# A change to a kernel

A Trainium2 kernel in raw Bass for eight cores. Each change is traced through the code before it is run; then its result is given, and at the end why.

## The inputs

From the reference program:

~~~python
D_MODEL = 1024
BATCH = 16
SEQ = 256
DEPTH = 4
DEC_BATCH = 8
DEC_SEQ = 1024
PAST_LEN = 256
GRID_W = 64
A_W = D_MODEL // 2
NA_HEADS = 8
NA_DH = (D_MODEL // 2) // NA_HEADS
NA_W = NA_HEADS * NA_DH
KH_MAX = 8
KW = 16
QB = 16
KB = QB + KW
POOL_W = D_MODEL // 2
POOL_WINDOWS = (2, 4, 8, 16)
N_POOL_GROUPS = 4
POOL_G = POOL_W // N_POOL_GROUPS
MLA_HEADS = 8
NOPE = 64
ROPE = 32
QK_DIM = NOPE + ROPE
V_DIM = 64
Q_LORA = 384
KV_LORA = 256
ROPE_BASE = 10000.0
MLP_HIDDEN = 4 * D_MODEL
N_EVEN = (DEPTH + 1) // 2
N_ODD = DEPTH // 2
Q_BLOCK = 128
DENSE_KEY_LIMIT = 1024
NEG_INF = -1e30
EPS = 1e-6
kernel_name = "hybrid_dit_prefix_ctx_step"
def setup_inputs(seed: int = 0) -> dict:
    key = jax.random.key(seed)
    ks = jax.random.split(key, 32)
    f32 = jnp.float32
    def nrm(k, shape, scale=1.0):
        return jax.random.normal(k, shape, f32) * scale
    def gain(k, shape):
        return 1.0 + 0.1 * jax.random.normal(k, shape, f32)
    D = D_MODEL
    even_in = 3 * A_W + 3 * NA_W
    odd_in = POOL_W + Q_LORA + KV_LORA + ROPE
    return {
        "x_prompt": nrm(ks[0], (BATCH, SEQ, D)),
        "x_sample": nrm(ks[1], (DEC_BATCH, DEC_SEQ, D)),
        "cache_na_k": nrm(ks[2], (DEC_BATCH, N_EVEN, PAST_LEN, NA_HEADS, NA_DH)),
        "cache_na_v": nrm(ks[3], (DEC_BATCH, N_EVEN, PAST_LEN, NA_HEADS, NA_DH)),
        "cache_mla_ckv": nrm(ks[4], (DEC_BATCH, N_ODD, PAST_LEN, KV_LORA)),
        "cache_mla_kpe": nrm(ks[5], (DEC_BATCH, N_ODD, PAST_LEN, ROPE)),
        "c": nrm(ks[6], (DEC_BATCH, D)),
        "c_ctx": nrm(ks[7], (D,)),
        "ada_w": nrm(ks[8], (DEPTH, D, 6 * D), 0.5 * D ** -0.5),
        "ada_b": nrm(ks[9], (DEPTH, 6 * D), 0.02),
        "norm1_g": gain(ks[10], (DEPTH, D)),
        "norm2_g": gain(ks[11], (DEPTH, D)),
        "mlp_w1": nrm(ks[12], (DEPTH, D, MLP_HIDDEN), D ** -0.5),
        "mlp_w2": nrm(ks[13], (DEPTH, MLP_HIDDEN, D), MLP_HIDDEN ** -0.5),
        "even_w_in": nrm(ks[14], (N_EVEN, D, even_in), D ** -0.5),
        "even_conv_w": nrm(ks[15], (N_EVEN, 3, A_W), 3 ** -0.5),
        "na_q_norm": gain(ks[16], (N_EVEN, NA_DH)),
        "na_k_norm": gain(ks[17], (N_EVEN, NA_DH)),
        "na_rpb": nrm(ks[18], (N_EVEN, NA_HEADS, 2 * KH_MAX - 1, 2 * KW - 1), 0.1),
        "even_w_out": nrm(ks[19], (N_EVEN, A_W + NA_W, D), (A_W + NA_W) ** -0.5),
        "odd_w_in": nrm(ks[20], (N_ODD, D, odd_in), D ** -0.5),
        "pool_w": nrm(ks[21], (N_ODD, N_POOL_GROUPS, POOL_G, POOL_G), POOL_G ** -0.5),
        "pool_scale": gain(ks[22], (N_ODD, POOL_W)),
        "q_a_norm": gain(ks[23], (N_ODD, Q_LORA)),
        "w_q_b": nrm(ks[24], (N_ODD, Q_LORA, MLA_HEADS * QK_DIM), Q_LORA ** -0.5),
        "kv_a_norm": gain(ks[25], (N_ODD, KV_LORA)),
        "w_kv_b": nrm(ks[26], (N_ODD, KV_LORA, MLA_HEADS * (NOPE + V_DIM)), KV_LORA ** -0.5),
        "mla_q_norm": gain(ks[27], (N_ODD, QK_DIM)),
        "mla_k_norm": gain(ks[28], (N_ODD, QK_DIM)),
        "odd_w_out": nrm(ks[29], (N_ODD, POOL_W + MLA_HEADS * V_DIM, D), (POOL_W + MLA_HEADS * V_DIM) ** -0.5),
    }
~~~

## The kernel

This version passes the check below. Parts that the changes do not touch are left out, as marked.

~~~python
from contextlib import ExitStack
import numpy as np
import concourse.bass as bass
import concourse.mybir as mybir
from concourse.bass_utils import run_bass_kernel_spmd
F32 = mybir.dt.float32
BF16 = mybir.dt.bfloat16
AF = mybir.ActivationFunctionType
ALU = mybir.AluOpType
AXX = mybir.AxisListType.X
NCORES = 8
D = 1024
# ... lines 13 to 15 left out
COST = dict(pe=0.0, act=0.62, dve=0.72, pool=1.1, sp=0.1)
class Book:
# ... lines 18 to 25 left out
    def done(self, name, *signal):
        self.total[name] = self.total.get(name, 0) + 1
        self.at[signal] = (name, self.total[name])
        self.by[signal] = self.step
        self.cost[self.step] = self.cost.get(self.step, 0.0) + COST[self.step[0]]
        return self.handle(name), 1
    def columns(self, n):
        self.cost[self.step] = self.cost.get(self.step, 0.0) + max(n / 2400.0 + 0.0025, 0.03)
    def landed(self, name, *signal, mb=1.0):
        self.total[name] = self.total.get(name, 0) + 16
        self.at[signal] = (name, self.total[name])
        self.by[signal] = self.step
        self.cost[self.step] = self.cost.get(self.step, 0.0) + (0.55 if self.step[0] == "pool" else 0.1)
        self.load[signal] = mb
        return self.handle(name), 16
    def after(self, engine, *signals):
        need = {}
        for s in signals:
            if s is None or self.counted is None:
                continue
            self.needs.setdefault(self.step, set()).add(s)
            name, v = self.counted[s]
            if v > self.seen.get((engine, name), 0):
                self.seen[engine, name] = need[name] = v
        return [(self.handle(name), v) for name, v in need.items()]
# ... lines 51 to 54 left out
    def take(self, what, *freed):
        slot = min(range(self.n), key=lambda k: self.until[k])
        self.i += 1
        before, self.freed[slot] = self.freed[slot], freed
        self.until[slot] = max([self.over.get(x, 0.0) for x in freed if x] + [0.001 * self.i])
        self.place[what] = slot
        return slot, before
    def of(self, what):
        return self.place[what] if what in self.place else self.placed.get(what, 0)
# ... lines 64 to 67 left out
        before, self.freed[b] = self.freed[b], freed
# ... lines 69 to 71 left out
    def take(self, zone, until, what, *freed):
        return self.hold(min(zone, key=lambda b: self.until[b]), until, what, *freed)
    def of(self, what):
        return self.place[what] if what in self.place else self.placed.get(what, 0)
# ... lines 76 to 94 left out
def later(book, due):
    due = {s: due.get(s, k) for s, k in book.planned.items()}
    for _ in range(60):
# ... lines 98 to 106 left out
def schedule(book, early):
# ... lines 108 to 110 left out
    over, start, clock, queue = {}, {}, dict(pe=0.0, act=0.0, dve=0.0, pool=0.0, sp=0.0), [0.0]
# ... lines 112 to 129 left out
    while any(heads.values()):
# ... lines 131 to 164 left out
GP = Group("P", [0], 4, [(0, 2), (2, 2)])
GS = Group("S", [1, 2], 8, [(0, 8)])
CPK = (("c", 16), ("adab", 192), ("n1g", 32), ("n2g", 32), ("convw", 24), ("gqna", 2), ("gkna", 2), ("pscale", 8),
       ("qag", 6), ("kvag", 4), ("gqn", 2), ("gkn", 2), ("gqr", 64), ("gkr", 64))
CPN = sum(n for _, n in CPK)
# ... lines 170 to 224 left out
def lay(T, span, steps):
    t0, t1 = span
    whole = sum(c for _, c in steps)
# ... lines 228 to 241 left out
def even_heads_S(l, cost_conv):
    steps = []
    for j in range(4):
        slots = [("cx" if n < 2 else "cb", j + 1, n, k) for n in range(3) for k in range(2)] if cost_conv and j < 3 else []
        for hf in range(2):
            for n, u in enumerate(UNITS[hf]):
                steps.append((("h", "S", l, j, hf, n), unit_cost(u)))
                if slots and n % 2 == 1:
                    kind, jj, w, k = slots.pop(0)
# ... lines 251 to 253 left out
def plan():
    T = {}
    st = []
    for G, w, k in ((GP, 0, 0), (GP, 1, 0), (GS, 0, 0), (GS, 1, 0), (GP, 2, 0), (GS, 0, 1), (GS, 1, 1), (GS, 2, 0)):
# ... lines 258 to 264 left out
        for G in (GP, GS):
            for k in range(G.nb):
                st += [(("cx", G.name, 0, j, k, w), MM) for w in range(2)]
        for G in (GP, GS):
# ... lines 269 to 282 left out
    for G, key in ((GP, "aP"), (GS, "aS")):
# ... lines 284 to 295 left out
    for l in (1, 3):
        for G, key in ((GP, "aP"), (GS, "aS")):
            n, S = G.name, G.name == "S"
            st = []
            def kvb(kb, nt):
                return [(("kn", n, l, kb, j), 1.2 if nt == 4 else 0.7) for j in range(4)] + \
# ... lines 302 to 319 left out
        for G, key in ((GP, "mP"), (GS, "mS")):
# ... lines 321 to 337 left out
        for G in (GP, GS):
# ... lines 339 to 372 left out
                    add("WC", ("wb", own, l, jp), ("even_w_in", l // 2, 8 + jp * 3), T["cb", fi, l, 2 * jp, 0, 2],
                        T["cb", g, l, 2 * jp + 1, nb - 1, 2] + 2, ("cb", g, l, 2 * jp + 1, nb - 1, 2))
    free = {"WC": [0.0] * N_WC, "WB": [0.0] * N_WB, "WA": [0.0] * 8}
    held = {k: [None] * len(v) for k, v in free.items()}
    loads, slot = [], {}
    for t0, res, what, src, t1, freed, ncol in sorted(use, key=lambda u: u[0]):
        room = 6 if what[0] == "ada" and res == "WA" and what[2] >= 8 else len(free[res])
        s = min(range(room), key=lambda x: free[res][x])
        due = max(t0 - (30.0 if what[:2] == ("ada", 0) else LEAD), free[res][s] + 0.3)
        loads.append((due, res, s, what, src, held[res][s], ncol))
        slot[what] = (res, s)
        free[res][s], held[res][s] = max(t1, due), freed
    loads.sort(key=lambda x: x[0])
    return loads, slot
ROUNDS, EARLY = 3, 10.0
SZ, BZ, PZ, JZ = 19008, 13056, 4608, 14592
ARENA_W = SZ + PZ
WA_AT = (4096, 5120, 9984, 11008, 12032, 13056, 6144, 7168)
WB_AT = 8960
def build(depth=4):
    return built()[0]
def built(rounds=ROUNDS, early=EARLY):
    T = plan()
    counted, placed, base, due, over = None, None, {}, {}, {}
    for n in range(rounds + 1):
        for _ in range(12):
            nc, book, rings = program(T, counted, placed, due, over)
            places = {k: r.place for k, r in rings.items()}
            same = counted == book.at and placed == places
            counted, placed, was = book.at, places, due
            due = later(book, base)
            if same and was == due:
                break
        print("round", n, "passes", _ + 1, same)
        if n < rounds:
            base, over = schedule(book, early)
            due = base
            print("scheduled", max(base.values()))
    return nc, book, rings
def program(T, counted, placed, due, over):
    nc = bass.Bass("TRN2", target_bir_lowering=False)
    loads, slot = tiles(T)
    def din(name, shape):
        return nc.dram_tensor(name, list(shape), F32, kind="ExternalInput").ap()
    def dout(name, shape):
        return nc.dram_tensor(name, list(shape), F32, kind="ExternalOutput").ap()
    xin = din("xin", (128, 3, 4096))
    cpk = din("cpk", (128, CPN))
    src = dict(ada_w=din("ada_w", (4, 24, 128, 2048)), mlp_w1=din("mlp_w1", (4, 16, 128, 2048)),
               mlp_w2=din("mlp_w2", (4, 16, 128, 2048)), even_w_in=din("even_w_in", (2, 12, 128, 2048)),
               even_w_out=din("even_w_out", (2, 4, 128, 2048)), odd_w_in=din("odd_w_in", (2, 4, 128, 2048)),
# ... lines 424 to 437 left out
    nak_out = dout("nak_out", (2, 512, 512))
    nav_out = dout("nav_out", (2, 512, 512))
    ckv_out = dout("ckv_out", (2, 256, 512))
    kpe_out = dout("kpe_out", (2, 512, 32))
    with ExitStack() as st:
        book = Book(nc, st, counted, due)
        done, landed, after = book.done, book.landed, book.after
        def sb(name, shape, dt=F32):
            return st.enter_context(nc.sbuf_tensor(name, list(shape), dt))
# ... lines 447 to 460 left out
        RS = sb("RS", (128, 2, 512))
        SQn = sb("SQn", (128, 2, 512), BF16)
        SQ = sb("SQ", (128, 2, 512), BF16)
        NT = sb("NT", (128, 2, 512))
        SM = sb("SM", (128, 4, 8))
# ... lines 466 to 469 left out
        def ring(name, n):
            rings[name] = Ring(n, (placed or {}).get(name, {}), over)
            return rings[name]
        banks = rings["banks"] = Banks((placed or {}).get("banks", {}), over)
        rSQn, rSQ, rRN, rRS, rNT, rSM = ring("SQn", 2), ring("SQ", 2), ring("RN", 1), ring("RS", 2), ring("NT", 2), ring("SM", 4)
        def view(lo, shape, dt=F32):
# ... lines 476 to 486 left out
        def slots(lo, n, shape, dt=F32):
            w = 1
            for s in shape[1:]:
                w *= s
            w = w if dt == F32 else (w + 1) // 2
            return [view(lo + k * w, shape, dt) for k in range(n)]
        WSLOT = dict(WC=[WC[:, s, :].rearrange("p (k c) -> p k c", k=8) for s in range(N_WC)],
                     WA=[view(lo, (128, 8, 256), BF16) for lo in WA_AT],
                     WB=slots(WB_AT, N_WB, (128, 8, 256), BF16))
# ... lines 496 to 525 left out
        def mlp_mem(G, l):
            m = Mem()
            lo = 0 if G.name == "S" else SZ
            m.hid = slots(lo, 2, (128, 8, G.n), BF16)
            n = 3 if G.name == "S" else 2
            m.msk = slots(lo + 8 * G.n, n, (128, 512), BF16)
            m.rmsk = ring("msk%s%d" % (G.name, l), n)
            return m
        def values(m, V):
            m.V = V
            m.vpair = lambda vt: V[:, vt * 4:vt * 4 + 4, :].rearrange("p j (s e) -> p j s e", e=64)[:, :, 0:3:2, :]
            m.vo = lambda vt, h: V[:, vt * 4 + h // 2, (h % 2) * 64:(h % 2) * 64 + 128]
        def even_mem(G, l):
            m, n = Mem(), G.name
            S = n == "S"
            lo = 0 if S else SZ
            m.q, m.k, m.aT = slots(lo, 3, (128, 4, G.n), BF16)
            lo = 6 * G.n if S else (JZ if l == 0 else BZ)
            nv = G.nt + (2 if S else 0)
            values(m, view(lo, (128, nv * 4, 192), BF16))
            lo += nv * 384
            m.cg, m.ub = slots(lo, 2, (128, G.n))
            lo += 2 * G.n
            if S:
                m.kc = view(lo, (128, 4, 256), BF16)
# ... lines 551 to 556 stand in the diff
                m.tt, m.rtt = slots(lo + 960, 2, (128, 4, 960), BF16), ring("tt%d" % l, 2)
            m.att = m.q
            return m
        def odd_mem(G, l):
            m, n = Mem(), G.name
            S = n == "S"
            nk = (256 if S else 0) + G.n
            lo = 0 if S else SZ
            m.KT = view(lo, (96, 8, nk), BF16)
            m.QT = view(lo + 4 * nk, (96, 8, G.n), BF16)
            lo += 4 * nk + 4 * G.n
            if not S:
                m.wk = view(lo, (128, 2, 512), BF16)
                lo = BZ
            nv = nk // 128
            values(m, view(lo, (128, nv * 4, 192), BF16))
            lo += nv * 384
            z1 = lo
            if S:
                m.wk = view(lo, (128, 2, 512), BF16)
                lo += 512
            m.wq = view(lo, (128, 3, 768), BF16)
            m.wv = view(lo + 1152, (128, 2, 512), BF16)
# ... lines 580 to 582 left out
            m.qt, m.rqt = slots(lo + 1280, 2, (128, 8, 96), BF16), ring("qt%s%d" % (n, l), 2)
            m.kp, m.rkp = slots(lo + 2048, 2, (128, 192), BF16), ring("kp%s%d" % (n, l), 2)
            m.sqq, m.rsqq = slots(lo + 2240, 2, (128, 384), BF16), ring("sqq%s%d" % (n, l), 2)
# ... lines 586 to 597 left out
            m.Pr, m.rPr = slots(lo + 1536, k, (128, 1024 if S else 512), BF16), ring("Pr%s%d" % (n, l), k)
# ... lines 599 to 603 left out
        AM = {(G.name, l): (odd_mem if l % 2 else even_mem)(G, l) for G in (GP, GS) for l in range(DEPTH)}
# ... lines 605 to 611 left out
        tms = slots(0, 8, (128, 512))
# ... lines 613 to 642 left out
        def free_V(G, l):
            if l == 0:
                return [("ada", 0, 7)] if G is GS else []
            if G is GS:
                return [("mf", "S", l - 1, 1, 7), ("epv", l, 3, 1)]
            return [("osv", l - 1, 7, 9)]
        def free_conv(G, l):
            return free_V(G, l) if l or G is GP else [("ada", 0, 19)]
# ... lines 651 to 667 left out
        def tensor(pe):
# ... lines 669 to 733 left out
            def out_proj(G, l):
                g, m = G.name, AM[G.name, l]
                lo, hi = (m.pool, m.att) if l % 2 else (m.aT, m.att)
                for k in range(G.nb):
                    for n in range(8):
# ... lines 739 to 745 left out
                        wt, sl = tile("wo", g, l, n // 2), slice(k * 512, (k + 1) * 512)
                        for kc in range(8):
                            i = mm(bank(b), wt[:, kc, n % 2 * 128:n % 2 * 128 + 128], lo[:, kc, sl] if kc < 4 else hi[:, kc - 4, sl], kc == 0, kc == 7)
                        i.then_inc(*done("attention output in PSUM", *lab))
            def qk_groups(G, l):
                for which, k, j in qk_order(G, l):
# ... lines 752 to 760 left out
                    i.then_inc(*done("queries and keys in PSUM", *lab))
# ... lines 762 to 769 left out
            def v_groups(G, l):
                own = "PS" if l == 0 else G.name
                for vt in range(G.nt):
                    yield T["v", G.name, l, vt]
                    lab = ("v", G.name, l, vt)
                    b, before = banks.take(ATT, T["v", G.name, l, vt] + 3.2, lab, ("V",) + lab[1:], ("vo",) + lab[1:] if G.name == "P" else None)
# ... lines 776 to 782 left out
                    i.then_inc(*done("values in PSUM", *lab))
# ... lines 784 to 811 left out
            def even_P_scores(l):
                m = AM["P", l]
                for j in range(4):
                    for s in range(2):
                        yield T["h", "P", l, j, s]
                        lab = (l, j, s)
                        sc, before = pair_banks(j * 2 + s, T["h", "P", l, j, s] + 2.0, ("eps",) + lab, ("epx",) + lab)
                        for w in after("pe", *before, ("qkn", "P", l, 0, 0, j), ("qkc", l, j)):
# ... lines 820 to 824 left out
                        i.then_inc(*done("scores in PSUM", "eps", *lab))
            def even_P_sums(l):
                m = AM["P", l]
                for j in range(4):
                    for s in range(2):
# ... lines 830 to 836 left out
                        p = m.Pr[m.rPr.of(("epx", l, j, s))]
                        for a in range(2):
                            for c in range(2):
                                i = mm(bank(4 + a)[:, s * 256:(s + 1) * 256], m.vo(s * 2 + c, 2 * j + a),
# ... lines 841 to 864 left out
            def even_S_sums(l):
                m = AM["S", l]
                for j in range(4):
                    for hf in range(2):
                        for n, (kind, rg, b) in enumerate(UNITS[hf]):
# ... lines 870 to 879 left out
                            p = m.Pr[m.rPr.of(("esx",) + lab)]
                            for a in range(2):
                                if kind == "c":
                                    i = mm(bank(4 + a), m.vo(vt, 2 * j + a), p[:, a * 512:(a + 1) * 512], n == 0, False, True)
                                else:
                                    c, r0, r1, u, i0 = rg
                                    av = bank(4 + a).rearrange("p (r x) -> p r x", x=64)
                                    i = mm(av[:, r0 - 8 * hf:r1 - 8 * hf, b * 24:b * 24 + 40], m.vo(vt, 2 * j + a),
                                           p[:, a * 512:a * 512 + (r1 - r0) * 40].rearrange("p (r x) -> p r x", x=40), False, n == 7, True)
                            i.then_inc(*done("attention sums in PSUM", "esv", *lab))
            def latents(G, l):
                g, S = G.name, G.name == "S"
                for k in range(G.nb):
                    hb = blk(G.tbs[k])
                    for kind, n in (("lk", 2), ("lq", 3)):
                        for c in range(n):
                            if kind == "lq" and c == 0:
# ... lines 897 to 906 left out
                                i.then_inc(*done("rotary keys in PSUM", *lab))
# ... lines 908 to 932 left out
            def key_groups(G, l):
                g, m = G.name, AM[G.name, l]
                for kb in ((0, 1, 2) if g == "S" else (0,)):
                    ncol = 256 if g == "S" and kb == 0 else 512
                    nt = ncol // 128
                    for j in range(4):
                        yield T["kn", g, l, kb, j]
                        lab = ("kn", g, l, kb, j)
                        b, before = banks.take(ATT, T["kn", g, l, kb, j] + 2.4, lab, ("knq",) + lab[1:], ("knK", g, l, kb, 2 * j), ("knK", g, l, kb, 2 * j + 1))
# ... lines 942 to 945 left out
                        i.then_inc(*done("keys in PSUM", *lab))
                    for t in range(nt):
# ... lines 948 to 954 left out
                        i.then_inc(*done("values in PSUM", *lab))
            def key_sums(G, l):
                g = G.name
                for kb in ((0, 1, 2) if g == "S" else (0,)):
                    nt = 2 if g == "S" and kb == 0 else 4
                    for j in range(4):
                        yield T["kn", g, l, kb, j] + LAG["ks"]
                        before = ()
                        if j == 0:
                            b, before = banks.take(ATT, T["kn", g, l, kb, 3] + LAG["kr"] + 0.6, ("kst", g, l, kb), ("rk", g, l, kb))
# ... lines 965 to 978 left out
                    i.then_inc(*done("turned keys in PSUM", "kT", g, l, kb))
# ... lines 980 to 1063 left out
            def odd_S_sums(l):
                m = AM["S", l]
                for h in range(8):
                    for c in range(10):
# ... lines 1068 to 1074 left out
                        p = m.Pr[m.rPr.of(("osx", l, h, c))]
                        for u in range(2):
                            i = mm(bank(4 + u), m.vo(c, h), p[:, u * 512:(u + 1) * 512], c == 0, c == 9, True)
# ... lines 1078 to 1090 left out
            def odd_P_sums(l):
                m = AM["P", l]
                for h in range(8):
                    for s in range(2):
# ... lines 1095 to 1100 left out
                        p = m.Pr[m.rPr.of(("opx", l, h, s))]
                        for c in range(2):
                            i = mm(bank(4 + h % 2)[:, s * 256:(s + 1) * 256], m.vo(2 * s + c, h), p[:, c * 256:(c + 1) * 256], c == 0, c == 1, True)
# ... lines 1104 to 1138 left out
        def scalar(act):
# ... lines 1140 to 1144 left out
            def rstd(name, what, npsum, need, inv_n, freed):
                s, before = (rRN if what[0] == "rstd" else rRS).take(what, freed)
                o = RT[:, :] if what[0] == "rstd" else RS[:, s, :]
                for w in after("act", *before, need, ("eps",)):
# ... lines 1149 to 1168 left out
            def norm_shifts(G, l, which, k):
# ... lines 1170 to 1173 left out
                for kc in range(8):
# ... lines 1175 to 1182 left out
                    else:
                        tm = NT[:, rNT.of(("tm",) + N + (kc,)), :]
# ... lines 1185 to 1223 left out
            def v_copies(G, l):
                g, m = G.name, AM[G.name, l]
                for vt in range(G.nt):
# ... lines 1227 to 1229 left out
                    for w in after("act", ("vo", g, l, vt) if G is GP else ("v", g, l, vt), *free_V(G, l)):
                        act.wait_ge(*w)
                    act.activation(out=m.vpair(vt), in_=psum("v", g, l, vt).rearrange("p (j s e) -> p j s e", j=4, s=2), func=AF.Copy).then_inc(
                        *done("values by ACT", "V", g, l, vt))
            def conv_copies(G, l, j):
                g, m, i = G.name, AM[G.name, l], l // 2
                for k in range(G.nb):
                    yield T["cx", g, l, j, k, 0] + MM + 0.2
                    sl = slice(k * 512, (k + 1) * 512)
                    o, x = m.cg[:, sl], psum("cx", g, l, j, k, 0)
                    need = [("aT", g, l, k, j - 1)] if j else free_conv(G, l)
                    for w in after("act", ("cx", g, l, j, k, 0), *need):
                        act.wait_ge(*w)
                    act.activation(out=rows(o) if G is GS else o, in_=grid(x) if G is GS else x, func=AF.Copy).then_inc(
                        *done("conv copies", "cg", g, l, j, k))
                yield T["cx", g, l, j, G.nb - 1, 1] + MM + 1.3
                for w in after("act", *[("ub", g, l, j, k) for k in range(G.nb)]):
                    act.wait_ge(*w)
                act.activation(out=m.cg[:, :], in_=m.ub[:, :], func=AF.Copy, scale=cw[:, i, 1, j:j + 1]).then_inc(*done("conv centre", "cw", g, l, j))
            def even_P_exps(l):
                m = AM["P", l]
                for j in range(4):
                    for s in range(2):
                        yield T["h", "P", l, j, s] + 0.55
                        lab = (l, j, s)
                        x, before = m.rPr.take(("epx",) + lab, ("epv",) + lab)
                        for w in after("act", *before, ("eps",) + lab, *free_V(GP, l)):
                            act.wait_ge(*w)
                        b = banks.of(("eps",) + lab)
                        act.activation(out=m.Pr[x], in_=ps[:, b * 512:(b + 2) * 512], func=AF.Exp).then_inc(*done("exps", "epx", *lab))
            def tables(l):
                m = AM["S", l]
                for j in range(4):
                    for u in range(4):
                        yield T["h", "S", l, j, 0, 0] - LAG["tab"] + u * 0.7
                        a, b = u // 2, u % 2
                        if u == 0:
                            x, before = m.rtt.take(("tab", l, j), ("esm", l, j, 1, 7))
                            for w in after("act", *before):
                                act.wait_ge(*w)
                        for w in after("act", ("stg", l, j, u)):
                            act.wait_ge(*w)
                        act.activation(out=m.tt[x][:, a * 2, b * 480:b * 480 + 480], in_=m.stg[m.rstg.of(("stg", l, j, u))], func=AF.Exp).then_inc(
                            *done("bias tables", "tab", l, j, u))
            def even_S_exps(l):
                m = AM["S", l]
                for j in range(4):
                    for hf in range(2):
                        for n, (kind, rg, bb) in enumerate(UNITS[hf]):
                            yield T["h", "S", l, j, hf, n] + 0.5
                            lab = (l, j, hf, n)
                            x, before = m.rPr.take(("esx",) + lab, ("esv",) + lab)
# ... lines 1282 to 1307 left out
            def rotary_key_copies(G, l):
                g, m = G.name, AM[G.name, l]
                for k in range(G.nb):
# ... lines 1311 to 1315 left out
                    act.activation(out=m.kraw[:, v0:v0 + 4, :], in_=psum("kpe", g, l, k)[:, 0:128].rearrange("p (q d) -> p q d", q=4), func=AF.Copy).then_inc(
                        *done("rotary keys", "kraw", g, l, k))
            def key_squares(G, l):
                g, m = G.name, AM[G.name, l]
                for kb in ((0, 1, 2) if G is GS else (0,)):
                    ncol = 256 if G is GS and kb == 0 else 512
                    c0 = vt0(G, kb) * 128
                    for j in range(4):
                        yield T["kn", g, l, kb, j] + 0.7
                        lab = (g, l, kb, j)
                        s, before = rSQ.take(("knq",) + lab, ("kst",) + lab)
                        for w in after("act", *before, ("kn",) + lab):
                            act.wait_ge(*w)
                        x = psum("kn", *lab)
# ... lines 1330 to 1332 left out
                        act.activation(out=m.KT[0:64, 2 * j, c0:c0 + ncol], in_=x[0:64, 0:ncol], func=AF.Copy, scale=gkn_sb[0:64, l // 2:l // 2 + 1]).then_inc(
                            *done("keys by ACT", "knK", g, l, kb, 2 * j))
            def value_copies(G, l):
                g, m = G.name, AM[G.name, l]
                for kb in ((0, 1, 2) if G is GS else (0,)):
                    for t in range(2 if G is GS and kb == 0 else 4):
# ... lines 1339 to 1344 left out
                        act.activation(out=m.vpair(vt), in_=psum("kv", g, l, kb, t).rearrange("p (j s e) -> p j s e", j=4, s=2), func=AF.Copy).then_inc(
                            *done("values by ACT", "V", g, l, vt))
            def key_rstd(G, l):
                g, m = G.name, AM[G.name, l]
                for k, kb in enumerate((0, 1, 2) if G is GS else (0,)):
                    nt, v0 = (2 if G is GS and kb == 0 else 4), vt0(G, kb)
                    yield T["kn", g, l, kb, 0]
# ... lines 1352 to 1356 left out
                    yield T["kn", g, l, kb, 3] + LAG["kr"]
                    f = m.rk[:, v0:v0 + nt, :].rearrange("p t h -> p (t h)")
                    for w in after("act", ("rks", g, l, kb), ("eps",)):
# ... lines 1360 to 1373 left out
            def query_squares(G, l):
                g, m = G.name, AM[G.name, l]
                for tt in range(G.nt):
# ... lines 1377 to 1384 left out
                    for w in after("act", ("qss", g, l, tt, 1), ("eps",)):
# ... lines 1386 to 1414 left out
            def odd_S_exps(l):
                m = AM["S", l]
                for h in range(8):
                    for c in range(10):
                        yield T["h", "S", l, h, c] + 0.6
                        x, before = m.rPr.take(("osx", l, h, c), ("osv", l, h, c))
# ... lines 1421 to 1424 left out
            def odd_P_exps(l):
                m = AM["P", l]
                for h in range(8):
                    for s in range(2):
                        yield T["h", "P", l, h, s] + 0.4
                        x, before = m.rPr.take(("opx", l, h, s), ("opv", l, h, s))
# ... lines 1431 to 1450 left out
        def vector(dve):
            def setup():
# ... lines 1453 to 1459 left out
                dve.memset(eps_sb[:], EPS).then_inc(*done("constants", "eps"))
# ... lines 1461 to 1483 left out
            def norm_scales(G, l, which, k):
# ... lines 1485 to 1493 left out
                else:
                    for kc in range(8):
                        yield htime(G, l, which, k, kc)
                        s, before = rNT.take(("tm",) + N + (kc,), ("h",) + N + (kc,))
# ... lines 1498 to 1500 left out
                        dve.scalar_tensor_tensor(out=NT[:, s, :], in0=yT[:, kc, blk(tb)], scalar=A[:, l, kc, G.m:G.m + 1], in1=r,
# ... lines 1502 to 1542 left out
                                 [("mf", g, l, k, n), ("ym", g, l, 2, 3, G.nb - 1, 1)])
            def out_proj(G, l):
                g = G.name
                for k, tb in enumerate(G.tbs):
                    for n in range(8):
                        yield T["o", g, l, k, n] + MM + 0.3
                        last = ("ym", g, l - 1, G.nb - 1, 7) if l else None
                        y_update(G, l, n, tb, psum("o", g, l, k, n), 16, ("yo", g, l, k, n), 0, [("o", g, l, k, n), last, ("mod", l, 11)])
            def head_scales(G, l):
                g, m = G.name, AM[G.name, l]
                for h, k, b, ready, t in heads_of(G, l):
                    yield t + LAG["av"] + 2.6
                    pn = slice(0, 64) if h % 2 == 0 else slice(64, 128)
                    r = RS[pn, rRS.of(("hr", g, l, k, h)), :]
                    need = [] if l % 2 == 0 else [("u", g, l, G.nt - 1)]
                    for w in after("dve", ("hr", g, l, k, h), *need):
                        dve.wait_ge(*w)
                    dve.tensor_tensor(out=m.att[pn, h // 2, k * 512:(k + 1) * 512], in0=bank(b)[pn, :], in1=r, op=ALU.mult).then_inc(
                        *done("attention", "att", g, l, k, h))
            def qk_scales(G, l):
                for which, k, j in qk_order(G, l):
                    g, m, i = G.name, AM[G.name, l], l // 2
                    lab, sl = (g, l, which, k, j), slice(k * 512, (k + 1) * 512)
# ... lines 1566 to 1572 stand in the diff
                        dve.wait_ge(*w)
                    gain = (gqna_sb if which == 0 else gkna_sb)[:, i:i + 1]
                    if which == 0 and G is GS:
                        for b in range(2):
# ... lines 1577 to 1583 stand in the diff
                g, m = G.name, AM[G.name, l]
                for vt in range(G.nt):
# ... lines 1586 to 1595 stand in the diff
                        dve.tensor_copy(out=m.vpair(vt), in_=x.rearrange("p (j s e) -> p j s e", j=4, s=2)).then_inc(
                            *done("values by DVE", "V", g, l, vt))
            def conv(G, l, j):
                g, m, i = G.name, AM[G.name, l], l // 2
                S = G is GS
                for k in range(G.nb):
                    yield T["cx", g, l, j, k, 1] + MM + 0.3
                    sl, x = slice(k * 512, (k + 1) * 512), psum("cx", g, l, j, k, 1)
                    o, c = m.ub[:, sl], m.cg[:, sl]
                    if S:
                        o, c, x = rows(o), rows(c), grid(x)
                    prev = ("cw2", g, l, j - 1) if j else None
                    for w in after("dve", ("cx", g, l, j, k, 1), ("cg", g, l, j, k), prev):
                        dve.wait_ge(*w)
                    dve.tensor_tensor(out=o, in0=x, in1=c, op=ALU.mult).then_inc(*done("conv products", "ub", g, l, j, k))
                yield T["cx", g, l, j, G.nb - 1, 1] + MM + 2.4
                for tap, name in ((0, "cw0"), (2, "cw2")):
                    parts = [(0, 1024)] if S else [(0, 256), (256, 512)]
                    for w in after("dve", ("cw" if tap == 0 else "cw0", g, l, j)):
                        dve.wait_ge(*w)
                    for (a, b) in parts:
                        o = m.cg[:, a + 1:b] if tap == 0 else m.cg[:, a:b - 1]
# ... lines 1618 to 1620 left out
                for k in range(G.nb):
                    yield T["cb", g, l, j, k, 2] + MM + 0.3
                    sl, x = slice(k * 512, (k + 1) * 512), psum("cb", g, l, j, k, 2)
                    o, c = m.aT[:, j, sl], m.cg[:, sl]
# ... lines 1625 to 1646 left out
            def even_S_biases(l):
                m = AM["S", l]
                two = lambda x, n: x.rearrange("p (a x) -> p a x", a=2)[:, :, 0:n]
                for j in range(4):
                    for hf in range(2):
                        for n, (kind, rg, b) in enumerate(UNITS[hf]):
# ... lines 1653 to 1657 left out
                            p = m.Pr[m.rPr.of(("esx",) + lab)]
# ... lines 1659 to 1662 left out
            def latent_scales(G, l):
                g, m, i = G.name, AM[G.name, l], l // 2
                for k in range(G.nb):
                    for kind, n in (("lk", 2), ("lq", 3)):
                        for c in range(n):
# ... lines 1668 to 1677 left out
                            else:
                                s, before = rNT.take(("lkn", l, c), ("ckp", l, c), ("ckvst", l, c))
                                o, need = NT[:, s, :], before
# ... lines 1681 to 1683 left out
            def keys(G, l):
                g, m, i = G.name, AM[G.name, l], l // 2
                for kb in ((0, 1, 2) if G is GS else (0,)):
                    ncol, nt, v0 = (256, 2, 0) if G is GS and kb == 0 else (512, 4, vt0(G, kb))
                    c0 = v0 * 128
                    yield T["kn", g, l, kb, 0] + 0.5
# ... lines 1690 to 1696 left out
                    for j in range(4):
                        yield T["kn", g, l, kb, j] + 1.9
                        for w in after("dve", ("knK", g, l, kb, 2 * j), ("gains",), *free_odd(G, l)):
                            dve.wait_ge(*w)
                        dve.tensor_scalar(out=m.KT[0:64, 2 * j + 1, c0:c0 + ncol], in0=psum("kn", g, l, kb, j)[64:128, 0:ncol],
                                          scalar1=gkn_sb[64:128, i:i + 1], scalar2=None, op0=ALU.mult).then_inc(*done("keys by DVE", "knK", g, l, kb, 2 * j + 1))
                    yield T["kn", g, l, kb, 3] + LAG["kr"] - 0.5
# ... lines 1704 to 1712 left out
            def value_copies(G, l):
                g, m = G.name, AM[G.name, l]
                for kb in ((0, 1, 2) if G is GS else (0,)):
                    for t in range(2 if G is GS and kb == 0 else 4):
# ... lines 1717 to 1722 left out
                        dve.tensor_copy(out=m.vpair(vt), in_=psum("kv", g, l, kb, t).rearrange("p (j s e) -> p j s e", j=4, s=2)).then_inc(
                            *done("values by DVE", "V", g, l, vt))
# ... lines 1725 to 1773 left out
            for G in (GP, GS):
                for l in range(DEPTH):
# ... lines 1776 to 1780 left out
                    else:
                        threads += [latent_scales(G, l), keys(G, l), value_copies(G, l), query_sums(G, l), query_scales(G, l), turned_queries(G, l),
                                    u_copies(G, l), pool_scales(G, l)]
            together(book, "dve", *threads)
        def gpsimd(pool):
# ... lines 1786 to 1793 left out
            def norm_shifts(G, l, which, k):
# ... lines 1795 to 1797 left out
                for kc in range(8):
# ... lines 1799 to 1803 left out
                    o, tm = hT[:, kc, blk(tb)], NT[:, rNT.of(("tm",) + N + (kc,)), :]
                    pool.tensor_scalar(out=grid(o) if blocks else o, in0=rows(tm) if blocks else tm, scalar1=mod[:, l, sh0 + kc, G.m:G.m + 1], scalar2=1.0,
                                       op0=ALU.add, op1=ALU.mult).then_inc(*done("GpSimd h", "h", *N, kc))
            def first_loads():
                for tb in range(3):
                    yield (-2.0, 36.0, 46.0)[tb]
                    pool.dma_start(out=yT[:, :, blk(tb)], in_=xin[:, tb].rearrange("p (c t) -> p c t", c=8)).then_inc(*landed("x%d loaded" % tb, "x", tb, mb=2.0))
                yield 60.0
                pool.dma_start(out=ident[:], in_=IDd).then_inc(*landed("ident loaded", "ident", mb=0.1))
            def weights():
                for due, res, s, what, key, before, ncol in loads:
# ... lines 1815 to 1826 left out
                    pool.dma_start(out=WSLOT[res][s][:, :, 0:ncol], in_=x.rearrange("p (k c) -> p k c", k=8)).then_inc(
                        *landed("%s%d loaded" % (res, s), "tile", *what))
            def free_WB(what):
                l = what[2]
                return [("esv", l, 3, 1, 7)] if l % 2 == 0 else [("osv", l, 7, 9)]
            def value_ones(G, l):
                t = T["v", G.name, l, 0] if l % 2 == 0 else T["kn", G.name, l, 0, 0]
                yield t - 1.0
                for w in after("pool", *(free_odd(G, l) if l % 2 else free_V(G, l))):
                    pool.wait_ge(*w)
                pool.memset(AM[G.name, l].V[:, :, 64:128], 1.0).then_inc(*done("ones beside values", "Vones", G.name, l))
            def even_caches(l):
                m, i = AM["S", l], l // 2
                yield T["v", "S", l, 7] + 2.0 if l else SPAN["c0"][0] + 3.0
                for w in after("pool", *(free_conv(GS, l) + free_V(GS, l))):
                    pool.wait_ge(*w)
                pool.dma_start(out=m.kc, in_=nakT[i].rearrange("p (c t) -> p c t", c=4)).then_inc(*landed("cached keys loaded", "kc", l, mb=0.5))
                for s in range(2):
                    pool.dma_start(out=m.V[:, 32:40, s * 128:s * 128 + 64], in_=nav[i][:, s * 512:(s + 1) * 512].rearrange("p (v e) -> p v e", v=8)).then_inc(
                        *landed("cached values loaded", "nav", l, mb=0.25))
            def key_copies(l):
                m = AM["P", l]
                for j in range(4):
# ... lines 1850 to 1856 stand in the diff
                yield t - 9.0
                for w in after("pool", *free_odd(G, l)):
                    pool.wait_ge(*w)
                if G is GS:
                    pool.dma_start(out=m.ck[:, :, 0:256], in_=ckvT[i].rearrange("p (k c) -> p k c", k=2)).then_inc(*landed("cached latents loaded", "ckc", l, mb=0.25))
                pool.dma_start(out=m.wk, in_=wkb[i].rearrange("p (k c) -> p k c", k=2)).then_inc(*landed("key weights loaded", "wk", g, l, mb=0.5))
                pool.dma_start(out=m.wv, in_=wvb[i].rearrange("p (k c) -> p k c", k=2)).then_inc(*landed("value weights loaded", "wv", g, l, mb=0.5))
                yield t - 2.0
                pool.dma_start(out=m.wq, in_=wqb[i].rearrange("p (k c) -> p k c", k=3)).then_inc(*landed("query weights loaded", "wq", g, l, mb=1.1))
            def pool_loads(G, l):
                g, m, i = G.name, AM[G.name, l], l // 2
                yield T["u", g, l, 0] + 3.0
                for w in after("pool", *free_u(G, l), *free_odd(G, l)):
                    pool.wait_ge(*w)
                pool.dma_start(out=m.PA.rearrange("p a t -> p (a t)"), in_=PAd).then_inc(*landed("pool windows loaded", "PA", g, l))
                pool.dma_start(out=m.pw.rearrange("p a t -> p (a t)"), in_=poolw[i]).then_inc(*landed("pool maps loaded", "pw", g, l))
            def rotation_tables(l):
                m, i = AM["S", l], l // 2
                gq_b = lambda a, b: gqr_sb[:, i, a:b].unsqueeze(1).broadcast_to([128, 8, b - a])
                yield T["kn", "S", l, 0, 0] + 1.0
                for w in after("pool", ("cs", l), ("gains",), *free_odd(GS, l)):
                    pool.wait_ge(*w)
# ... lines 1879 to 1886 left out
            def latent_copies(l):
                m = AM["P", l]
                for c in range(2):
# ... lines 1890 to 1892 left out
                    pool.tensor_copy(out=m.ck[:, c, :], in_=NT[:, rNT.of(("lkn", l, c)), :]).then_inc(*done("P latents", "ckp", l, c))
            def rotary_keys(G, l):
                g, m, i = G.name, AM[G.name, l], l // 2
                for kb in ((0, 1, 2) if G is GS else (0,)):
# ... lines 1897 to 1899 left out
                    yield T["kn", g, l, kb, 0] + 0.6
# ... lines 1901 to 1907 left out
                    if G is GP or kb == 0:
                        pool.tensor_tensor(out=kpv, in0=kr, in1=gk, op=ALU.mult).then_inc(*done("rotated keys", "kp", g, l, kb))
# ... lines 1910 to 1924 left out
                    pool.tensor_tensor(out=kpv[:, :, 16:32], in0=m1[:, :, 16:32], in1=m2[:, :, 16:32], op=ALU.add).then_inc(
                        *done("rotated keys", "kp", g, l, kb))
# ... lines 1927 to 1958 left out
                        threads += [odd_loads(G, l), pool_loads(G, l), rotary_keys(G, l), rotary_queries(G, l)]
                        threads += [latent_copies(l)] if G is GP else [rotation_tables(l)]
            together(book, "pool", *threads)
        def sync(sp):
            stores = []
            def first_load():
                yield -3.0
                sp.dma_start(out=cst[:], in_=cpk).then_inc(*landed("constants loaded", "cst"))
            def table_loads(l):
                m, i = AM["S", l], l // 2
                for j in range(4):
                    for u in range(4):
                        yield T["h", "S", l, j, 0, 0] - LAG["tab"] - 5.0 + u * 0.7
                        s, before = m.rstg.take(("stg", l, j, u), ("tab", l, j, u))
                        for w in after("sp", *before, *free_tables(l)):
                            sp.wait_ge(*w)
                        sp.dma_start(out=m.stg[s], in_=rpbx[i, 4 * j + u]).then_inc(*landed("bias table %d loaded" % s, "stg", l, j, u))
            def odd_loads(l):
                m, i = AM["S", l], l // 2
                yield T["kn", "S", l, 0, 0] - 9.0
                for w in after("sp", *free_odd(GS, l)):
                    sp.wait_ge(*w)
# ... lines 1981 to 2001 stand in the diff
                    yield T["lk", "P", l, 0, 1] + LAG["ln"] + 0.8 * c + 1.0
                    for w in after("sp", ("lkn", "P", l, 0, c)):
                        sp.wait_ge(*w)
                    s = rNT.of(("lkn", l, c))
                    sp.dma_start(out=ckv_out[i, c * 128:(c + 1) * 128, :], in_=NT[:, s, :]).then_inc(*landed("NT%d stored" % s, "ckvst", l, c))
                yield T["kpe", "P", l, 0] + 8.0
                for w in after("sp", ("kraw", "P", l, 0)):
                    sp.wait_ge(*w)
                sp.dma_start(out=kpe_out[i].rearrange("(q p) d -> p q d", p=128), in_=m.kraw[:, 0:4, :]).then_inc(*landed("rotary keys stored", "kpest", l))
            def y_stores(G):
                for k, tb in enumerate(G.tbs):
                    for x in range(2):
                        n0 = x * 4
                        yield T["mf", G.name, 3, k, n0 + 3] + 3.5
                        for w in after("sp", ("ym", G.name, 3, k, n0 + 3)):
                            sp.wait_ge(*w)
                        sp.dma_start(out=y_out[:, n0:n0 + 4, blk(tb)], in_=yT[:, n0:n0 + 4, blk(tb)]).then_inc(
                            *landed("y stored", "yst", G.name, k, x))
            threads = [first_load(), y_stores(GP), y_stores(GS)]
            for l in (0, 2):
                threads += [table_loads(l), even_stores(l), value_stores(l)]
            for l in (1, 3):
                threads += [odd_loads(l), latent_stores(l)]
            together(book, "sp", *threads)
            ends = [("yst", G.name, k, x) for G in (GP, GS) for k in range(G.nb) for x in range(2)]
            ends += [("nakst", l, j) for l in (0, 2) for j in range(4)] + [("navst", l, vt) for l in (0, 2) for vt in range(4)]
            ends += [("ckvst", l, c) for l in (1, 3) for c in range(2)] + [("kpest", l) for l in (1, 3)]
            for w in after("sp", *ends):
                sp.wait_ge(*w)
# ... lines 2031 to 2088 left out
def _prep_core(inp, sh, c):
# ... lines 2090 to 2098 left out
    m["cpk"] = np.ascontiguousarray(np.concatenate([cp[k] for k, _ in CPK], 1))
# ... lines 2100 to 2106 left out
def kernel(**inputs):
# ... lines 2108 to 2117 left out
    res = run_bass_kernel_spmd(nc, in_maps, core_ids=list(range(NCORES)))
# ... lines 2119 to 2125 left out
    for c in range(NCORES):
# ... lines 2127 to 2129 left out
        for s in range(2):
            nak[2 * c + s] = np.asarray(R[c]["nak_out"])[:, :, s * 256:(s + 1) * 256].transpose(0, 2, 1).reshape(2, 256, 8, 64)
            nav[2 * c + s] = np.asarray(R[c]["nav_out"])[:, s * 256:(s + 1) * 256].reshape(2, 256, 8, 64)
# ... lines 2133 to 2135 left out
~~~

## The check

Each version is built for the chip and then run in the instruction-level simulator with its race detector on. The run must end, and the outputs must be finite and agree with the reference within bounds. A version can fail by a data race, a semaphore race, a deadlock, NaN or inf, wrong values, a read of memory that it has not written, or a refusal by the build. The simulator fills memory that was never written with NaN and refuses most reads of bytes that still belong to an earlier tile.

## Change 1, to the kernel above

~~~diff
--- before.py
+++ after.py
@@ -551,6 +551,8 @@
                 lo += 512
             m.Pr = slots(lo, 3 if S else 2, (128, 1024), BF16)
             m.rPr = ring("Pr%s%d" % (n, l), 3 if S else 2)
+            if not S:
+                m.stage = slots(lo, 2, (128, 512))
             lo += 512 * (3 if S else 2)
             if S:
                 m.stg, m.rstg = slots(lo, 2, (128, 480)), ring("stg%d" % l, 2)
@@ -1566,7 +1568,8 @@
                     yield T["qk", g, l, which, k, j] + LAG["qkn"]
                     r, x = RS[:, rRS.of(("qkr",) + lab), :], psum("qk", *lab)
                     if which == 1 and G is GP:
-                        s, before = rNT.take(("kn", l, j), ("qkc", l, j), ("nakst", l, j))
+                        s, before = m.rPr.take(("kn", l, j), ("qkc", l, j), ("nakst", l, j))
+                        before = list(before) + free_V(G, l)
                     else:
                         before = ()
                     for w in after("dve", ("qkr",) + lab, ("gqna",), *before, *free_q(G, l)):
@@ -1577,7 +1580,7 @@
                             ins = dve.scalar_tensor_tensor(out=rows(m.q[:, j, sl])[:, :, b], in0=grid(x)[:, :, b], scalar=gain, in1=grid(r)[:, :, b],
                                                            op0=ALU.mult, op1=ALU.mult)
                     else:
-                        o = m.q[:, j, sl] if which == 0 else (m.k[:, j, sl] if G is GS else NT[:, s, :])
+                        o = m.q[:, j, sl] if which == 0 else (m.k[:, j, sl] if G is GS else m.stage[s])
                         ins = dve.scalar_tensor_tensor(out=o, in0=x, scalar=gain, in1=r, op0=ALU.mult, op1=ALU.mult)
                     ins.then_inc(*done("normed queries and keys", "qkn", *lab))
             def v_copies(G, l):
@@ -1586,10 +1589,10 @@
                     yield T["v", g, l, vt] + 1.95
                     x = psum("v", g, l, vt)
                     if G is GP:
-                        s, before = rNT.take(("vo", l, vt), ("navst", l, vt))
-                        for w in after("dve", ("v", g, l, vt), *before):
+                        s, before = m.rPr.take(("vo", l, vt), ("navst", l, vt))
+                        for w in after("dve", ("v", g, l, vt), *before, *free_V(G, l)):
                             dve.wait_ge(*w)
-                        dve.tensor_copy(out=NT[:, s, :], in_=x).then_inc(*done("P values for the store", "vo", g, l, vt))
+                        dve.tensor_copy(out=m.stage[s], in_=x).then_inc(*done("P values for the store", "vo", g, l, vt))
                     elif vt % 2:
                         for w in after("dve", ("v", g, l, vt), *free_V(G, l)):
                             dve.wait_ge(*w)
@@ -1850,7 +1853,7 @@
                     yield T["qk", "P", l, 1, 0, j] + LAG["qkn"] + 1.0
                     for w in after("pool", ("qkn", "P", l, 1, 0, j), *free_q(GP, l)):
                         pool.wait_ge(*w)
-                    pool.tensor_copy(out=m.k[:, j, :], in_=NT[:, rNT.of(("kn", l, j)), :]).then_inc(*done("P keys", "qkc", l, j))
+                    pool.tensor_copy(out=m.k[:, j, :], in_=m.stage[m.rPr.of(("kn", l, j))]).then_inc(*done("P keys", "qkc", l, j))
             def odd_loads(G, l):
                 g, m, i = G.name, AM[G.name, l], l // 2
                 t = T["kn", "S", l, 0, 0] if G is GS else T["lk", g, l, 0, 0]
@@ -1981,21 +1984,21 @@
                 sp.dma_start(out=m.kraw[:, 0:2, :], in_=kpec[i].rearrange("p (c d) -> p c d", c=2)).then_inc(*landed("cached rotary keys loaded", "krc", l))
                 sp.dma_start(out=m.cs.rearrange("p a t d -> p (a t d)"), in_=CSd).then_inc(*landed("rotation tables loaded", "cs", l))
             def even_stores(l):
-                i = l // 2
+                i, m = l // 2, AM["P", l]
                 for j in range(4):
                     yield T["qk", "P", l, 1, 0, j] + LAG["qkn"] + 1.0
                     for w in after("sp", ("qkn", "P", l, 1, 0, j)):
                         sp.wait_ge(*w)
-                    s = rNT.of(("kn", l, j))
-                    sp.dma_start(out=nak_out[i, j * 128:(j + 1) * 128, :], in_=NT[:, s, :]).then_inc(*landed("NT%d stored" % s, "nakst", l, j))
+                    s = m.rPr.of(("kn", l, j))
+                    sp.dma_start(out=nak_out[i, j * 128:(j + 1) * 128, :], in_=m.stage[s]).then_inc(*landed("P keys %d stored" % s, "nakst", l, j))
             def value_stores(l):
-                i = l // 2
+                i, m = l // 2, AM["P", l]
                 for vt in range(4):
                     yield T["v", "P", l, vt] + 2.8
                     for w in after("sp", ("vo", "P", l, vt)):
                         sp.wait_ge(*w)
-                    s = rNT.of(("vo", l, vt))
-                    sp.dma_start(out=nav_out[i, vt * 128:(vt + 1) * 128, :], in_=NT[:, s, :]).then_inc(*landed("NT%d stored" % s, "navst", l, vt))
+                    s = m.rPr.of(("vo", l, vt))
+                    sp.dma_start(out=nav_out[i, vt * 128:(vt + 1) * 128, :], in_=m.stage[s]).then_inc(*landed("P values %d stored" % s, "navst", l, vt))
             def latent_stores(l):
                 i, m = l // 2, AM["P", l]
                 for c in range(2):
~~~

### Trace

1. The hunks, in order.
- `even_mem`: for P, `m.stage = slots(lo, 2, (128, 512))`, F32, at the same `lo` as `m.Pr`.
- `qk_scales`: the P keys take a slot of `m.rPr` instead of `rNT`; `free_V` is added to the waits.
- Same function: the output is `m.stage[s]` instead of `NT[:, s, :]`.
- DVE `v_copies`: the `vo` copy takes from `m.rPr` and writes `m.stage[s]`; `free_V` is added.
- `key_copies` (GpSimd): reads `m.stage[m.rPr.of(("kn", l, j))]`.
- `even_stores` and `value_stores` (SP): DMA from `m.stage[s]`; the semaphore names become "P keys %d stored" and "P values %d stored".

2. Bytes of the alias. `m.Pr = slots(lo, 3 if S else 2, (128, 1024), BF16)`: the width is 1024, halved to 512 words, so P slots sit at lo and lo+512. `m.stage` has width 512 words in F32, also at lo and lo+512. Stage slot s is exactly Pr slot s, and one ring of 2 governs both. `lo` still advances by 1024 words, so nothing grows. For l = 0, lo = 14592 + 4·384 + 2·512 = 17152, ending at 18176, below SZ = 19008. At l = 2 it runs from 13056 + 1536 + 1024 = 15616 to 16640. The space is in bounds.

3. Operand legality. DVE writes F32 SBUF from one PSUM input, a gain scalar and an SBUF rstd. GpSimd copies F32 SBUF to BF16 SBUF and touches no PSUM. SP DMAs move F32 to F32 with 128 rows of 512 columns. All are allowed. The label names agree: `take(("kn", l, j), ...)` with `of(("kn", l, j))`, and `("vo", l, vt)` likewise.

4. Store semaphores. Are two stores in flight on one semaphore? For a repeat of slot s, the new key waits for the prior occupant's `nakst`, and the new value for `navst`. Keys and values have separate names, and within a layer each name belongs to one slot. A slot cannot be refilled before its earlier store has landed, provided the ring's `before` follows machine order. That proviso needs the ring itself.

5. The ring. `take` runs while instructions are emitted: it picks `min(range(self.n), key=lambda k: self.until[k])`, then `before, self.freed[slot] = self.freed[slot], freed`. So `before` is whatever the previous caller of `take` registered. The order of `take` calls is the build's order, not the order in which the chip uses the slot. The old `rNT` takes printed are all in `vector`: `norm_scales`, `kn`, `vo`, `lkn`. The old P `m.rPr` takes printed are all in `scalar`. Within one engine, `together` emits threads for that engine in time order. Now one ring is taken from two engine functions.

6. Which function emits first? They are defined as `tensor`, `scalar`, `vector`, `gpsimd`, `sync`. The registering lines fall in the part left out (2031 to 2088). `of` falls back on `self.placed`, so a reader emitted ahead of its taker works after one pass, and that does not fix the order. The printed definition order puts `scalar` ahead of `vector`; the trace follows it, and step 9 takes the other order.

7. Trips with `scalar` first, l = 0. `even_P_exps` makes 8 takes: (j,s) = (0,0) gets slot 0 with nothing from any earlier take, (0,1) the other slot likewise, (1,0) waits on an earlier `epv`, and so on to (3,1). With `over` empty, `until` is 0.001·i, so the slots alternate; at the end slot 0 holds freed `("epv",0,3,0)` and slot 1 `("epv",0,3,1)`. Then `vector` emits `kn` for j = 0: it takes slot 0, and `before` = `("epv",0,3,0)`. On the first pass `counted` is None and no wait appears. On the second pass `after("dve", ...)` finds the signal counted and emits a wait for it, because DVE has no earlier reason to have seen that count.

8. Can that wait be met? `epv(0,3,0)` is the PE sum over `m.Pr[m.rPr.of(("epx", l, j, s))]` for j = 3. The exp behind it waits on `("eps",) + lab`, the scores. The scores wait on `("qkn", "P", l, 0, 0, j), ("qkc", l, j)`. `qkc` for j is GpSimd's `key_copies`, which waits on `("qkn", "P", l, 1, 0, j)`. That signal comes from the DVE instruction of `qk_scales`. DVE issues in order and key j = 0 is held at the front, so keys 1 to 3 are behind it as well. Key 0 waits on sum (3,0), which needs exp (3,0), scores (3,0), key copy 3 and key 3, which is behind key 0 on DVE. This is a closed cycle. With `over` filled, the slot choice may change, but after eight exp takes on two slots the choice normally falls on a slot freed by an `epv`, and any `epv` needs its own j's key, which comes after or at the waiting key. If a first key did escape by waiting on `epv(0,0,s)`, it would still wait on itself.

In the same order the first exps carry no wait on `navst` or `nakst`, so the exps would also be unordered with the stores that read those bytes. The cycle is met first, since no P exp can be reached.

9. The other order, `vector` first. The eight DVE takes come first; the first two exps then wait on the last occupants' `qkc` with `nakst`, or `navst`. From the ring, DVE's keys wait only on earlier stores and copies. That version closes: exps wait on stores, stores wait on DVE, and no arrow comes back from exp to key. `before = list(before) + free_V(G, l)` covers the earlier tenant by the same signals as the exps use.

10. Remaining places. `value_stores` waits on `("vo", "P", l, vt)` and `even_stores` on `qkn`, both written before the reads. `after("pool", ...)` in `key_copies` keeps its `qkn` wait. For S, `m.k` is still used and `m.stage` is not read, since the expression picks it only when `G` is not `GS`. `latent_copies` still uses `rNT`, unaffected.

11. Weighing. The one serious point is the ring taken from two engine functions. With the functions emitted in the order of their definitions, the first P key waits on a head sum that needs that layer's keys: a cycle on every schedule, met either in `schedule` or in the run. The race of exps with stores ranks below it. Only a `vector`-before-`scalar` registration, in the part left out, would avoid it. The forecast is a deadlock.

Verdict before the run: it deadlocks (chance of passing: 20 in 100).

### Result

The version deadlocked.

~~~text
DeadlockException: Deadlock detected!
simulate(): machine quiescent with 5 timeline(s) still parked — deadlock:
  Core 0: DVE waits for PE, PE waits for DVE.
  Core 0: DVE is stuck at I-20465 (EventSemaphore, just before kernel.py:1584): attention sums in PSUM (Sem142) is 0 and must be >= 7. PE I-1151 (Matmult, kernel.py:673) would add 1, but comes 637 instructions after I-514, where PE is stuck; 335 more instructions would add to it.
  Core 0: PE is stuck at I-514 (EventSemaphore, just before kernel.py:673): normed queries and keys (Sem123) is 4 and must be >= 5. DVE I-20466 (TensorScalarPtr, kernel.py:1584) would add 1, but comes 1 instruction after I-20465, where DVE is stuck; 43 more instructions would add to it.
  Core 0: SP is stuck at I-25604 (EventSemaphore, just before kernel.py:1993): normed queries and keys (Sem123) is 4 and must be >= 5. DVE I-20466 (TensorScalarPtr, kernel.py:1584) would add 1, but comes 1 instruction after I-20465, where DVE is stuck; 43 more instructions would add to it.
  Core 0: PL is stuck at I-24197 (EventSemaphore, just before kernel.py:1796): norm squares (Sem196) is 17 and must be >= 18. ACT I-15868 (Activation, kernel.py:1163) would add 1, but comes 1 instruction after I-15867, where ACT is stuck; 174 more instructions would add to it.
  Core 0: ACT is stuck at I-15867 (EventSemaphore, just before kernel.py:1163): norm sums in PSUM (Sem102) is 8 and must be >= 9. PE I-554 (Matmult, kernel.py:673) would add 1, but comes 40 instructions after I-514, where PE is stuck; 87 more instructions would add to it.
~~~

## Trying a fix

Step 8 found this cycle, with step 7's `epv` (3,0): it is the seventh sum, hence DVE's wait for Sem142 >= 7 at 0. PE waits for Sem123 >= 5, the key at I-20466. Repair: a ring only DVE takes from, with exps waiting for every stage reader.

~~~diff
--- before.py
+++ after.py
@@ -553,5 +553,5 @@
             m.rPr = ring("Pr%s%d" % (n, l), 3 if S else 2)
             if not S:
-                m.stage = slots(lo, 2, (128, 512))
+                m.stage, m.rstage = slots(lo, 2, (128, 512)), ring("stage%d" % l, 2)
             lo += 512 * (3 if S else 2)
             if S:
@@ -1256,4 +1256,5 @@
                         lab = (l, j, s)
                         x, before = m.rPr.take(("epx",) + lab, ("epv",) + lab)
+                        before = list(before) + [(what, l, a) for what in ("qkc", "nakst", "navst") for a in range(4)]
                         for w in after("act", *before, ("eps",) + lab, *free_V(GP, l)):
                             act.wait_ge(*w)
@@ -1569,5 +1570,5 @@
                     r, x = RS[:, rRS.of(("qkr",) + lab), :], psum("qk", *lab)
                     if which == 1 and G is GP:
-                        s, before = m.rPr.take(("kn", l, j), ("qkc", l, j), ("nakst", l, j))
+                        s, before = m.rstage.take(("kn", l, j), ("qkc", l, j), ("nakst", l, j))
                         before = list(before) + free_V(G, l)
                     else:
@@ -1590,5 +1591,5 @@
                     x = psum("v", g, l, vt)
                     if G is GP:
-                        s, before = m.rPr.take(("vo", l, vt), ("navst", l, vt))
+                        s, before = m.rstage.take(("vo", l, vt), ("navst", l, vt))
                         for w in after("dve", ("v", g, l, vt), *before, *free_V(G, l)):
                             dve.wait_ge(*w)
@@ -1854,5 +1855,5 @@
                     for w in after("pool", ("qkn", "P", l, 1, 0, j), *free_q(GP, l)):
                         pool.wait_ge(*w)
-                    pool.tensor_copy(out=m.k[:, j, :], in_=m.stage[m.rPr.of(("kn", l, j))]).then_inc(*done("P keys", "qkc", l, j))
+                    pool.tensor_copy(out=m.k[:, j, :], in_=m.stage[m.rstage.of(("kn", l, j))]).then_inc(*done("P keys", "qkc", l, j))
             def odd_loads(G, l):
                 g, m, i = G.name, AM[G.name, l], l // 2
@@ -1990,5 +1991,5 @@
                     for w in after("sp", ("qkn", "P", l, 1, 0, j)):
                         sp.wait_ge(*w)
-                    s = m.rPr.of(("kn", l, j))
+                    s = m.rstage.of(("kn", l, j))
                     sp.dma_start(out=nak_out[i, j * 128:(j + 1) * 128, :], in_=m.stage[s]).then_inc(*landed("P keys %d stored" % s, "nakst", l, j))
             def value_stores(l):
@@ -1998,5 +1999,5 @@
                     for w in after("sp", ("vo", "P", l, vt)):
                         sp.wait_ge(*w)
-                    s = m.rPr.of(("vo", l, vt))
+                    s = m.rstage.of(("vo", l, vt))
                     sp.dma_start(out=nav_out[i, vt * 128:(vt + 1) * 128, :], in_=m.stage[s]).then_inc(*landed("P values %d stored" % s, "navst", l, vt))
             def latent_stores(l):
~~~

Keys and values then wait only for earlier stage readers and `free_V`, so no arrow runs from a sum back to a key of its layer. The exps wait for all copies and stores, which orders the shared bytes. No bytes are added. The new risk is a PE order in which a value group follows the scores and waits for a bank that a held ACT instruction frees; the plan lines that decide it are left out. Passing is more likely than not. Chance of passing: 68 in 100.

The patched version passed the check.

The run confirms that the separate ring and the added exp waits pass together; neither was tested alone, and the patched version was not run on a chip. It cures the fault and keeps the aliased staging. It orders more than the shared bytes need: even the first exp waits for the stores of both slots. The forecast's "wait only for" is false: keys also wait for `("qkr",) + lab`, `("gqna",)` and `free_q`, values for `("v", g, l, vt)`. Its bank risk was a guess at left-out plan lines.

## Why change 1 failed

The deciding rule is in the code: `before, self.freed[slot] = self.freed[slot], freed` returns the previous occupant in emission order, not in time order. The order of the functions follows from the message, which numbers ACT's instructions below DVE's. Before the change these lines were protected by staging in `NT` through `rNT`, whose printed takes are all in `vector`.

A chip would hang too (not run): the Trainium skill gives DVE as strict FIFO, has matmuls run in program order, and lists unsatisfiable waits as a cause of hangs.

The trace in hindsight. The forecast was right, and steps 7 and 8 decided it. The totals recount as well: 336 attention sums and 48 normed results.

Step 4 overstates one detail: a refill waits for the signals of the slot's previous occupant, so a value that follows a key waits for that key's `qkc` and `nakst`, not for a `navst`.

Step 6 took the emission order from the definitions, since the registering lines are left out; the result settles it as `scalar` before `vector`, so the branch in step 9 did not occur. Step 8 closed the cycle through `qkc`; PE actually stopped earlier, directly on the normed count. The PE line that asks for it is not printed; it is likely a bank release.

Step 8's second fault, exps unordered with the stores, was never reached by a run. The patched version closes it, because its exps wait for `qkc`, `nakst` and `navst`.

To carry over. When a change makes two engines' emitters take from one slot ring whose release list follows emission order, check that no inherited wait names work that depends on the waiting instruction or on one behind it in its queue; when two rings share bytes, order their uses against each other, with an added wait wherever no chain of waits does so already.
